# A change to a kernel

A Trainium2 kernel in raw Bass. Each change is traced through the code before it is run; then its result is given, and at the end why.

## The inputs

From the reference program:

~~~python
D_MODEL = 1024
BATCH = 1
SEQ = 128
DEPTH = 2
DEC_BATCH = 1
DEC_SEQ = 256
PAST_LEN = 128
GRID_W = 64
EPS = 1e-6
NEG_BIG = -1e30
ATTN_QBLK = 128
A_HEADS = 4
A_DIM = 32
ROPE_BASE = 10000.0
B_HEADS = 4
B_DK = 64
B_DV = 64
B_CHUNK = 32
C_HEADS = 4
C_DIM = 64
NA_WIN_H = 8
NA_WIN_W = 16
NA_QW = 16
NA_KW = NA_QW + NA_WIN_W
D_GROUPS = 4
D_GROUP_DIM = 64
A_W = A_HEADS * 2 * A_DIM
B_KW = B_HEADS * B_DK
B_VW = B_HEADS * B_DV
C_W = C_HEADS * C_DIM
D_W = D_GROUPS * D_GROUP_DIM
MIX_W = A_W + B_VW + C_W + D_W
PROJ_SPLITS = (A_W, A_W, A_W, B_KW, B_KW, B_KW, B_VW, B_VW, C_W, C_W, C_W, D_W)
PROJ_W = 3 * A_W + 3 * B_KW + 2 * B_VW + 3 * C_W + D_W
N_EXPERTS = 16
N_GROUPS = 4
TOP_K = 2
D_EXPERT = 512
kernel_name = "hybrid_dit_prefix_step"
_drawn_inputs = setup_inputs
def setup_inputs(seed: int = 0) -> dict:
    key = jax.random.key(seed)
    ks = jax.random.split(key, 26)
    f32 = jnp.float32
    nrm = lambda k, shape, s: jax.random.normal(k, shape, f32) * s
    return {
        "x_prompt": nrm(ks[0], (BATCH, SEQ, D_MODEL), 1.0),
        "x_sample": nrm(ks[1], (DEC_BATCH, DEC_SEQ, D_MODEL), 1.0),
        "cache_diff_k": nrm(ks[2], (DEC_BATCH, DEPTH, A_HEADS, PAST_LEN, 2 * A_DIM), 1.0),
        "cache_diff_v": nrm(ks[3], (DEC_BATCH, DEPTH, A_HEADS, PAST_LEN, 2 * A_DIM), 1.0),
        "cache_na_k": nrm(ks[4], (DEC_BATCH, DEPTH, C_HEADS, PAST_LEN, C_DIM), 1.0),
        "cache_na_v": nrm(ks[5], (DEC_BATCH, DEPTH, C_HEADS, PAST_LEN, C_DIM), 1.0),
        "state_hgrn": nrm(ks[6], (DEC_BATCH, DEPTH, 2, B_HEADS, B_DK, B_DV), 0.5),
        "c": nrm(ks[7], (DEC_BATCH, D_MODEL), 1.0),
        "c_ctx": nrm(ks[8], (D_MODEL,), 1.0),
        "norm1_g": 1.0 + nrm(ks[9], (DEPTH, D_MODEL), 0.05),
        "norm2_g": 1.0 + nrm(ks[10], (DEPTH, D_MODEL), 0.05),
        "ada_w": nrm(ks[11], (DEPTH, D_MODEL, 6 * D_MODEL), 0.5 * D_MODEL ** -0.5),
        "ada_b": nrm(ks[12], (DEPTH, 6 * D_MODEL), 0.02),
        "w_in": nrm(ks[13], (DEPTH, D_MODEL, PROJ_W), D_MODEL ** -0.5),
        "w_out": nrm(ks[14], (DEPTH, MIX_W, D_MODEL), MIX_W ** -0.5),
        "diff_lambda": nrm(ks[15], (DEPTH, 4, A_DIM), 0.1),
        "diff_subln_g": 1.0 + nrm(ks[16], (DEPTH, 2 * A_DIM), 0.05),
        "hgrn_lb_logits": nrm(ks[17], (DEPTH, 2, B_KW), 0.5),
        "hgrn_norm_g": 1.0 + nrm(ks[18], (DEPTH, B_DV), 0.05),
        "na_rpb": nrm(ks[19], (DEPTH, C_HEADS, 2 * NA_WIN_H - 1, 2 * NA_WIN_W - 1), 0.5),
        "router_w": nrm(ks[20], (D_MODEL, N_EXPERTS), D_MODEL ** -0.5),
        "router_b": nrm(ks[21], (N_EXPERTS,), 0.01),
        "moe_w_gate": nrm(ks[22], (DEPTH, N_EXPERTS, D_MODEL, D_EXPERT), D_MODEL ** -0.5),
        "moe_w_up": nrm(ks[23], (DEPTH, N_EXPERTS, D_MODEL, D_EXPERT), D_MODEL ** -0.5),
        "moe_w_down": nrm(ks[24], (DEPTH, N_EXPERTS, D_EXPERT, D_MODEL), D_EXPERT ** -0.5),
        "final_norm_g": 1.0 + nrm(ks[25], (D_MODEL,), 0.05),
    }
def setup_inputs(seed=0):
    import zlib
    import numpy as np
    out = dict(_drawn_inputs(seed))
    spreads = {}
    factors = {'state_hgrn': 8.0, 'hgrn_norm_g': 4.049}
    for name, (base, spread) in spreads.items():
        noise = np.random.default_rng([zlib.crc32(name.encode()), seed]).standard_normal(out[name].shape)
        drawn = base * np.exp(spread * noise) if base else spread * noise
        out[name] = __import__('jax').numpy.asarray(drawn.astype(out[name].dtype))
    for name, factor in factors.items():
        out[name] = (out[name] * factor).astype(out[name].dtype)
    return out
~~~

## The kernel

This version passes the check below. Parts that the changes do not touch are left out, as marked.

~~~python
import math
from contextlib import ExitStack
import numpy as np
import concourse.bass as bass
from concourse import mybir
F32 = mybir.dt.float32
U32 = mybir.dt.uint32
ALU = mybir.AluOpType
ACT = mybir.ActivationFunctionType
AX = mybir.AxisListType.X
P = 128
D = 1024
KC = D // P
L = 2
NT = 3
T = NT * P
H = 4
HP = 2
GRID_W = 64
EPS = 1e-6
NE = 16
FE = 512
FC = FE // P
BANKS = 8
SLOTS = 4
ESLOTS = 6
BLK = 4096
LEVELS = [64, 32, 16, 8, 4, 2, 1]
NLEV = len(LEVELS)
GRAM = NLEV + 1
DCOLS = 2 * NLEV * P + 4 * P + 2
TINY = 2.0 ** -60
RPB_H, RPB_W = 15, 31
RPER = 2 * GRID_W - 1
ADA_FIRST = [0, 1, 2, 3]
ADA_REST = list(range(4, 12))
# ... lines 37 to 49 stand in the diff
PRE = [[("ada", 0, j) for j in ADA_FIRST if l == 0] + [("win", l, j) for j in WIN_ORDER] + [("ada", m, j) for m, j in BETWEEN[l]]
       + [("wout", l, j) for j in range(2)] + [("ada", m, j) for m, j in AHEAD[l]] for l in range(L)]
# ... lines 52 to 57 left out
    for blk, slot in list(zip(PRE[l], MIX_SLOTS[l])) + [(("expert", l, q), EXPERT_SLOTS[l][q % ESLOTS]) for q in range(3 * NE)]:
# ... lines 59 to 71 left out
UNITS = [(t, hp) for t in range(NT) for hp in range(HP)]
# ... lines 73 to 87 left out
    kind = what[0]
    if kind in ("cq", "ck", "cvdu"):
# ... lines 90 to 126 left out
def place_jobs():
    place, n, uses = {}, 0, [0] * BANKS
    for l in range(L):
# ... lines 130 to 134 left out
        if AHEAD[l]:
            b = EJOBS.index("u")
            uses[b] += 1
# ... lines 138 to 144 stand in the diff
            place[("cm", l, n_cm // 2, n_cm % 2)] = (b, uses[b])
    return place
def hybrid_step(nc, x_prompt, x_sample, cache_diff_k, cache_diff_v, cache_na_k, cache_na_v, state_hgrn, ada_w, ada_b,
# ... lines 148 to 151 left out
    with ExitStack() as ctx:
        def sb(name, shape, dt=F32):
            return ctx.enter_context(nc.sbuf_tensor(name, shape, dt))
        def sem(name):
            return ctx.enter_context(nc.semaphore(name))
# ... lines 157 to 160 left out
        big = sb("big", [P, 7168])
        dbuf = sb("dbuf", [P, 2 * DCOLS])
        bbuf = sb("bbuf", [P, 3852])
        attT = sb("attT", [P, len(UNITS) * 2, P])
# ... lines 165 to 175 left out
        lst = sb("lst", [P, NE, 4], U32)
        lsto = sb("lsto", [P, 4], U32)
# ... lines 178 to 185 stand in the diff
            v = buf[:, at:at + int(np.prod(shape))]
            if len(shape) == 1:
                return v
            return v.rearrange(f"p ({' '.join(names)}) -> p {' '.join(names)}", **dict(zip(names, shape)))
        def strided(v, offset, *dims):
            return bass.AP(v.tensor, v.offset + offset, [list(v.ap[0])] + [list(d) for d in dims])
# ... lines 192 to 204 left out
        ybuf = carve(big, NT * D, 2, D)
        sS = carve(big, NT * D + 2 * D, FE)
        zb = carve(big, NT * D + 2 * D + FE, FE)
        sU = carve(big, NT * D + 2 * D + 2 * FE, FE)
        def by_chunk(v):
            return v.rearrange("p (c q) -> p q c", c=FC)
        def in_rows(v):
            return v.rearrange("p (q c) -> p q c", c=FC)
# ... lines 213 to 217 left out
        late = carve(bbuf, NT * D, LATE, NT, P)
        fin = ring[:, SLOTS - 1, 0:D]
        junk = carve(big, 2 * NT * D, D)
        qT = carve(bbuf, 0, HP, T)
        kT = carve(bbuf, HP * T, 2, HP, T)
# ... lines 223 to 228 stand in the diff
        F = carve(dbuf, 4 * HP * T, 2, HP, T)
        dec = [dbuf[:, u * DCOLS:(u + 1) * DCOLS] for u in range(2)]
# ... lines 231 to 234 left out
        akT = carve(slot3, 8 * T, HP, 4 * P)
        squares = carve(mprod[:, :, :].rearrange("p a b -> p (a b)"), 0, NT, 256)
# ... lines 237 to 242 stand in the diff
        lamt = carve(mflat, 0, L, 4, 32)
        Ud = carve(hT[:, :, :].rearrange("p a b -> p (a b)"), 0, 2, 768)
# ... lines 245 to 247 left out
        def cst(*shape):
            v = carve(const, o[0], *shape)
            o[0] += int(np.prod(shape))
            return v
# ... lines 252 to 260 left out
        tri = cst(P)
        eidx, erow, ridx = cst(NE), cst(NE), cst(MAXOV)
# ... lines 263 to 268 stand in the diff
        par_lb = carve(par, 2 * L * KC + 48 * L, L, 4)
# ... lines 270 to 291 left out
        rtr_at = [0]
        def rtr(*shape):
            v = carve(attT[:, :, :].rearrange("p a b -> p (a b)"), rtr_at[0], *shape)
            rtr_at[0] += int(np.prod(shape))
            return v
# ... lines 297 to 301 left out
        eqv, oh1, oh2, rest, slotc = (rtr(NT * 4, 4) for _ in range(5))
        both, tmp3 = strided(oh1, 0, [NT * NE, 2], [NE, NT], [1, NE]), rtr(2, NT, NE)
        slotf = rtr(NT, 2)
        place6, kept = rtr(2 * NT), rtr(2 * NT)
# ... lines 306 to 312 stand in the diff
        den = rtr(NT)
        gates = rtr(NT, NE)
        full = [sem(f"bank{b}_filled") for b in range(BANKS)]
        free = [sem(f"bank{b}_read_out") for b in range(BANKS)]
        landed = [sem(f"slot{s}_landed") for s in range(ESLOTS)]
        d_x, d_const, d_par, d_row, d_out = (sem(n) for n in ("x_landed", "consts_landed", "params_landed", "rows_landed", "outputs_stored"))
        d_st, d_y = sem("scan_states_stored"), sem("y_stored")
        d_tabs, d_nk = sem("masks_and_records_landed"), sem("new_keys_stored")
        d_skew = sem("skew_rows_written")
        d_hrow = sem("hidden_rows_stored")
        s_inpl, s_lst = sem("slot_columns_ready"), sem("slot_lists_ready")
        d_yr = [sem(f"expert_rows_landed{t}") for t in range(NT)]
# ... lines 325 to 330 stand in the diff
                                        "table_cleared", "slots_scattered", "blocks_again", "slots_ready", "table_ready", "vector_step")} for l in range(L)]
        table = nc.dram_tensor("slot_table", (NE * T, 4), U32, kind="Internal").ap()
        hrow = nc.dram_tensor("hidden_rows", (T, D), F32, kind="Internal").ap()
        yrow = nc.dram_tensor("expert_rows", (2 * T, D), F32, kind="Internal").ap()
        skew = nc.dram_tensor("skew_rows", (L * H * RPB_H, GRID_W, RPER), F32, kind="Internal").ap()
        d_cache, d_state, d_bias, d_fin = (sem(n) for n in ("cache_landed", "state_landed", "bias_landed", "final_gain_landed"))
        ch_dve, ch_act, ch_pool = (sem(n) for n in ("vector_step", "scalar_step", "pool_step"))
        s_expc, s_sc, s_lbl, s_lbe = (sem(n) for n in ("exp_c_ready", "silu_c_ready", "init_exponents_ready", "init_exps_ready"))
        s_ss, s_xn = (sem(n) for n in ("sumsq_ready", "xnorm_ready"))
        s_mod, s_e, s_f, s_lf = (sem(n) for n in ("modulation_ready", "exp_z_ready", "forget_ready", "log_forget_ready"))
        s_diff, s_dec, s_X = (sem(n) for n in ("exponents_ready", "decays_ready", "operands_ready"))
        s_rope, s_bias, s_mx, s_pr, s_w = (sem(n) for n in ("rope_done", "bias_masked", "neg_max_ready", "c_latent_probs_ready", "weights_ready"))
        s_pss, s_psd, s_post = (sem(n) for n in ("sub_meansq_ready", "sub_deviations_ready", "subnorm_ready"))
        s_rows, s_half, s_up = sem("modulation_blocks_read"), sem("up_halves_copied"), sem("up_halves_added")
        s_yh = sem("result_halves_copied")
# ... lines 346 to 350 left out
        def begin(pe, job, i=0):
            b, nth = bank(job, i)
            if place[job][1] > 1:
                pe.wait_ge(free[b], nth - 1)
            return ps[:, b, :]
        def place_of(job):
            return ps[:, bank(job)[0], :]
        def ready(eng, job, i=0):
            b, nth = bank(job, i)
            eng.wait_ge(full[b], nth)
            return ps[:, b, :]
        def moved(eng, job, i=0):
            b, nth = bank(job, i)
            eng.wait_ge(free[b], nth)
        def release(eng, ins, job, i=0):
            b, nth = bank(job, i)
            ins.then_inc(free[b], 1)
            eng.wait_ge(free[b], nth)
# ... lines 369 to 374 left out
        def block_read(sp, blk):
            if blk[0] == "ada":
# ... lines 377 to 392 stand in the diff
            t, hp = UNITS[u]
# ... lines 394 to 400 left out
            at = NLEV * 2 * P
# ... lines 402 to 407 left out
        def gate_of(e):
            at = slice(e, e + 1) if isinstance(e, int) else bass.ds(e, 1)
            return lst[:, at, 2].bitcast(F32)
# ... lines 411 to 419 left out
        def _(sp):
            sp.dma_start(par[:, :], params).then_inc(d_par, 16)
            def overflow_weights(l):
# ... lines 423 to 425 left out
                with sp.If(n_ov > 0):
                    for q in range(3, ESLOTS):
                        blk = ("expert", l, q)
                        sp.wait_ge(landed[SLOT_OF[blk]], 16 * NTH[blk])
                    sp.wait_ge(o_["table_ready"], 1)
                    with sp.Fori(0, n_ov) as r:
# ... lines 432 to 436 left out
                        sp.wait_ge(o_["tensor"], 4 * r + 4)
# ... lines 438 to 446 stand in the diff
                for i_n, blk in enumerate(ISSUE[l]):
                    kind, m, j = blk
# ... lines 449 to 489 left out
        def _(pool):
            n_pool = [0]
            def step(ins):
                n_pool[0] += 1
                ins.then_inc(ch_pool, 1)
                pool.wait_ge(ch_pool, n_pool[0])
# ... lines 496 to 506 left out
            for l in range(L):
# ... lines 508 to 551 left out
                for h in range(H):
                    for qt in range(2):
                        for r2 in range(2):
                            at = ((l * H + h) * RPB_H + 7 - 2 * qt - r2) * GRID_W * RPER + GRID_W - 1
# ... lines 556 to 591 left out
                    ins.then_inc(s_post, 1)
# ... lines 593 to 599 stand in the diff
                pool.wait_ge(s_lst, 2 * l + 2)
# ... lines 601 to 603 left out
                with pool.If(n_ov > 0):
# ... lines 605 to 613 left out
                    with pool.Fori(0, n_ov) as r:
                        row = pool.value_load(ovt[0:1, bass.ds(r + (1 + MAXOV), 1)], min_val=0, max_val=(NE - 1) * T + 3 * CAP)
                        pool.dma_start(lsto[0:CAP, :], table[bass.ds(row, CAP)]).then_inc(o_["list_landed"], 16)
                        pool.wait_ge(o_["list_landed"], 16 * r + 16)
                        pool.sem_inc(pool_passed, 1)
                        pool.indirect_dma_start(xov[0:CAP, :], None, hrow, bass.IndirectOffsetOnAxis(lsto[0:CAP, 0:1], 0)).then_inc(o_["gathered"], 16)
# ... lines 620 to 624 left out
                        pool.sem_inc(pool_passed, 1)
# ... lines 626 to 638 stand in the diff
            pool.wait_ge(d_st, 16 * HP * 2 * L)
        @block.scalar
        def _(act):
            n_act = [0]
            def step(ins):
                n_act[0] += 1
                ins.then_inc(ch_act, 1)
                act.wait_ge(ch_act, n_act[0])
            def apart(ins):
                n_act[0] += 1
                ins.then_inc(ch_act, 1)
# ... lines 650 to 711 left out
            for l in range(L):
# ... lines 713 to 838 left out
                act.activation(score, logit, ACT.Exp, scale=-1.0).then_inc(s_re, 1)
# ... lines 840 to 873 stand in the diff
                def first_picks(t):
                    act.wait_ge(d_yr[t], 32 * (l + 1))
                    act.activation(yr[0][:, t, :], yr[0][:, t, :], ACT.Copy, scale=kept[:, t:t + 1]).then_inc(s_kept, 1)
# ... lines 877 to 879 left out
                with act.If(n_ov > 0):
                    with act.Fori(0, n_ov) as r:
                        act.wait_ge(o_["tensor"], 4 * r + 2)
                        act.activation(sS[0:CAP], ps[0:CAP, 2, :], ACT.Silu).then_inc(o_["scalar"], 1)
# ... lines 884 to 890 stand in the diff
                    for e in range(EXP_PER_BODY):
# ... lines 892 to 897 left out
        def _(dve):
            n_dve = [0]
            def step(ins):
                n_dve[0] += 1
                ins.then_inc(ch_dve, 1)
                dve.wait_ge(ch_dve, n_dve[0])
            def apart(ins):
                n_dve[0] += 1
                ins.then_inc(ch_dve, 1)
# ... lines 907 to 1041 left out
            for l in range(L):
# ... lines 1043 to 1236 left out
                dve.tensor_tensor(inplace, places[:, 0:CAP].unsqueeze(1).broadcast_to([P, 2 * NT, CAP]),
                                  place6.unsqueeze(2).broadcast_to([P, 2 * NT, CAP]), ALU.is_equal).then_inc(s_inpl, 1)
                release(dve, dve.tensor_tensor(posn, p[:, 0:NT * NE].rearrange("p (t e) -> p t e", t=NT),
# ... lines 1240 to 1280 stand in the diff
                with dve.If(n_ov > 0):
                    n_own = [0]
                    def own(ins):
                        n_own[0] += 1
                        ins.then_inc(o_["vector_step"], 1)
                        dve.wait_ge(o_["vector_step"], n_own[0])
# ... lines 1287 to 1294 left out
                    def over_experts(v):
                        return v.unsqueeze(1).broadcast_to([P, MAXOV, NE])
                    own(dve.tensor_tensor(mat, over_experts(pexc), rb, ALU.is_le))
                    own(dve.tensor_tensor(mat2, over_experts(pin), rb, ALU.is_gt))
                    own(dve.tensor_tensor(mat, mat, mat2, ALU.mult))
# ... lines 1300 to 1306 stand in the diff
                    own(dve.tensor_copy(ovt[0:1, 1:1 + MAXOV], oeid[0:1, :]))
                    dve.tensor_copy(ovt[0:1, 1 + MAXOV:1 + 2 * MAXOV], orow[0:1, :]).then_inc(o_["table_ready"], 1)
                    dve.wait_ge(o_["slots_ready"], 1)
                    dve.wait_ge(o_["table_ready"], 1)
                    with dve.Fori(0, n_ov) as r:
# ... lines 1312 to 1322 left out
                        sub(dve.tensor_copy(zTg.rearrange("p a b -> p (a b)"), ps[:, 4, 0:FC * CAP]), 3)
                        dve.wait_ge(o_["tensor"], 4 * r + 4)
# ... lines 1325 to 1335 stand in the diff
                step(dve.tensor_tensor(late[0:CAP].rearrange("p j t c -> p (j t) c"), places[0:CAP].unsqueeze(1).broadcast_to([CAP, LATE * NT, P]),
                                       tokf[0:CAP].rearrange("p j t -> p (j t)").unsqueeze(2).broadcast_to([CAP, LATE * NT, P]), ALU.is_equal))
# ... lines 1338 to 1372 left out
        def _(pe):
# ... lines 1374 to 1377 left out
            def fill(ins, job, i=0):
                ins.then_inc(full[bank(job, i)[0]], 1)
# ... lines 1380 to 1429 left out
            for l in range(L):
# ... lines 1431 to 1515 left out
                            kw = {"tile_position": (r.start, 0)} if m == "A" else {}
# ... lines 1517 to 1702 left out
                def turn_rows(i, es):
                    pe.wait_ge(d_g[es % 2], i * (16 * EXP_PER_BODY // 2) + 16 * (NE // 2 * l + es // 2 + 1))
                    for b in range(2):
                        turn(f"xt{b}", i * EXP_PER_BODY + es, [xg[0:CAP, es % 2, k * P:(k + 1) * P] for k in range(4 * b, 4 * b + 4)])
                def quarter(p, g, a, w, start, stop):
                    return pe.matmul(p[QT * g:QT * (g + 1), :], a, w, start=start, stop=stop, tile_position=(0, QT * g))
# ... lines 1709 to 1715 stand in the diff
                            blk = ("expert", l, 3 * (EXP_PER_BODY + es) + {"a": -1, "u": 0, "dn1": 1}[kind])
                            per_body = 3 * EXP_PER_BODY // ESLOTS
                            pe.wait_ge(landed[SLOT_OF[blk]], i * (16 * per_body) + 16 * (NTH[blk] - per_body))
                        return slot_of(SLOT_OF[blk]).rearrange("p (k n) -> p k n", k=kc)
# ... lines 1720 to 1761 stand in the diff
                with pe.If(n_ov > 0):
# ... lines 1763 to 1766 left out
                    with pe.Fori(0, n_ov) as r:
# ... lines 1768 to 1773 left out
                        wg, wu = (ring[:, q, :].rearrange("p (k n) -> p k n", k=KC) for q in range(2))
# ... lines 1775 to 1797 left out
                for e in range(EXP_PER_BODY):
                    expert(NBODY - 1, e, next_=(e < EXP_PER_BODY - 1))
# ... lines 1800 to 1818 stand in the diff
def constants():
# ... lines 1820 to 1822 left out
    parts = [np.eye(P)]
# ... lines 1824 to 1841 left out
    parts.append(np.tile(np.array([4.0, 3.0, 2.0, 1.0]), (P, 1)))
    parts.append(np.triu(np.ones((P, P)), 1))
    parts += [np.tile(v.astype(np.float64), (P, 1)) for v in (np.arange(NE), np.arange(NE) * T, np.arange(MAXOV))]
    parts.append((np.arange(P)[:, None] % 32 == np.arange(NE)[None]).astype(np.float64))
    parts.append(np.full((P, 1), EPS))
# ... lines 1847 to 1852 stand in the diff
    tok, k = np.arange(T), np.arange(2)
# ... lines 1854 to 1894 left out
~~~

## The check

Each version is built for the chip and then run in the instruction-level simulator with its race detector on. The run must end, and the outputs must be finite and agree with the reference within bounds. A version can fail by a data race, a semaphore race, a deadlock, NaN or inf, wrong values, a read of memory that it has not written, or a refusal by the build. The simulator fills memory that was never written with NaN and refuses most reads of bytes that still belong to an earlier tile.

## Change 1, to the kernel above

~~~diff
--- before.py
+++ after.py
@@ -37,13 +37,32 @@
 WIN_ORDER = [2, 0, 1, 3, 4, 5]
 EXP_PER_BODY = 4
 CAP = 96
-MAXOV = 7
+SMALL = 64
+FIXED = 2
+CAPS = [CAP] * 2 + [SMALL] * 2 + [CAP] * 10 + [SMALL] * 2
+RANKS = NE - FIXED
+NLARGE = CAPS[FIXED:].count(CAP)
+RANK_OF = [CAPS[FIXED:at].count(CAPS[at]) + (0 if CAPS[at] == CAP else NLARGE) for at in range(FIXED, NE)]
+MAXOV = 9
 QT = 32
 NOWHERE = 1 << 20
 EMPTY = 1024
 EJOBS = ["xt0", "xt1", "zt", "a", "dn0", "dn1", "u"]
 NBODY = NE // EXP_PER_BODY
 LATE = 2
+assert sorted(RANK_OF) == list(range(RANKS)) and RANK_OF[-LATE:] == list(range(RANKS - LATE, RANKS))
+LARGE_ONLY = ("u", "dn1")
+def uses_before(kind, e):
+    if kind == "small":
+        return sum(c == SMALL for c in CAPS[:e])
+    return sum(c == CAP for c in CAPS[:e]) if kind in LARGE_ONLY else e
+def use_of(kind, i, es):
+    if isinstance(i, int):
+        return uses_before(kind, i * EXP_PER_BODY + es)
+    per_body = uses_before(kind, 2 * EXP_PER_BODY) - uses_before(kind, EXP_PER_BODY)
+    return i * per_body + (uses_before(kind, EXP_PER_BODY + es) - per_body)
+def cap_of(i, es):
+    return CAPS[i * EXP_PER_BODY + es] if isinstance(i, int) else CAPS[EXP_PER_BODY + es]
 HELD = [4, None]
 BETWEEN = [[(l, j) for j in ADA_REST] for l in range(L)]
 AHEAD = [[(l + 1, j) for j in ADA_FIRST if l + 1 < L] for l in range(L)]
@@ -138,7 +157,7 @@
             place[("mod", group(*AHEAD[l][-1]))] = (b, uses[b])
         for b, kind in enumerate(EJOBS):
             place[(kind, l)] = (b, uses[b] + 1)
-            uses[b] += NE
+            uses[b] += uses_before(kind, NE)
         for n_cm, kind in enumerate(("xt0", "xt1", "a", "u", "zt", "dn0")):
             b = EJOBS.index(kind)
             uses[b] += 1
@@ -178,8 +197,9 @@
         pay = sb("pay", [P, NT, 2, 4], U32)
         slotu = sb("slotu", [P, NT, 2], U32)
         ovt = sb("ovt", [1, 1 + 2 * MAXOV], mybir.dt.int32)
+        ordt = sb("ordt", [1, RANKS], mybir.dt.int32)
         rtmp = sb("rtmp", [P, 512])
-        small = sb("small", [P, 226])
+        small = sb("small", [P, 200])
         ps = ctx.enter_context(nc.psum_tensor("ps", [P, BANKS, 512], F32))
         def carve(buf, at, *shape):
             names = "abcde"[:len(shape)]
@@ -223,6 +243,9 @@
         C2 = carve(bbuf, 3 * HP * T, HP, NT, 258)
         inplace = carve(bbuf, 20 * P, 2 * NT, CAP)
         record = carve(bbuf, 20 * P + 2 * NT * CAP, 2 * NT, 3, NE)
+        moved_lists = carve(bbuf, 0, RANKS, 3, RANKS)
+        lists = carve(bbuf, 3 * RANKS * RANKS, 3 * NE)
+        picked = carve(bbuf, 3 * RANKS * RANKS + 3 * NE, RANKS, 3)
         oA, oB, oC = (tok[:, :, c:c + 256] for c in (AQ, BV, AK))
         Z = carve(dbuf, 0, 2, HP, T)
         E = carve(dbuf, 2 * HP * T, 2, HP, T)
@@ -237,6 +260,12 @@
         xg = carve(dbuf, 0, 2, D)
         hTg = carve(dbuf, 2 * D, 2, KC, CAP)
         zTg = carve(dbuf, 2 * D + 2 * KC * CAP, FC, CAP)
+        def rows_turned(at, cap):
+            return carve(dbuf, 2 * D + at * KC * CAP, KC, cap)
+        def turned_rows(p, cap):
+            return p[:, 0:4 * CAP].rearrange("p (a b) -> p a b", a=4)[:, :, 0:cap]
+        def products_turned(cap):
+            return carve(dbuf, 2 * D + 2 * KC * CAP, FC, cap)
         mflat = mprod[:, :, :].rearrange("p a b -> p (a b)")
         rows2 = carve(dbuf, 2 * D + 2 * KC * CAP + FC * CAP, 512)
         rows = rtmp[:, :]
@@ -263,6 +292,7 @@
         fold16 = cst(NE)
         eps = cst(1)
         places, known = cst(P), cst(2 * NT, 2)
+        rank_at = cst(RANKS)
         assert o[0] == consts.shape[1]
         par_g1, par_g2 = carve(par, 0, L, KC), carve(par, L * KC, L, KC)
         par_ab = carve(par, 2 * L * KC, L, 48)
@@ -306,7 +336,12 @@
         tokf = rtr(LATE, NT)
         posn, selm = rtr(NT, NE), rtr(NT, NE)
         cnt, novv, pin, pexc, ex2 = (rtr(NE) for _ in range(5))
-        mat, mat2 = rtr(MAXOV, NE), rtr(MAXOV, NE)
+        above_at = rtr_at[0]
+        above = rtr(RANKS, RANKS)
+        perm_at = rtr_at[0]
+        perm = rtr(RANKS, RANKS)
+        mat, mat2 = (carve(attT[:, :, :].rearrange("p a b -> p (a b)"), at, MAXOV, NE) for at in (above_at, perm_at))
+        key, erank, over, order, is_late = rtr(RANKS), rtr(NE), rtr(NE), rtr(RANKS), rtr(NE)
         oeid, orow = rtr(MAXOV), rtr(MAXOV)
         m1, m2, gsc, gsel = (rtr(NT * 4) for _ in range(4))
         gm = rtr(NT)
@@ -325,6 +360,7 @@
         d_g = [sem(f"gathered{i}") for i in range(2)]
         d_sc = [sem(f"expert_rows_stored{i}") for i in range(2)]
         s_sel, s_nov = (sem(n) for n in ("choices_ready", "overflow_count_ready"))
+        s_order, s_perm, s_silu = (sem(n) for n in ("expert_order_ready", "ordered_lists_ready", "small_silu_ready"))
         s_late, s_kept, d_init = sem("late_rows_known"), sem("rows_of_kept_picks"), sem("expert_rows_first_written")
         sync_passed, pool_passed = sem("sync_passed"), sem("pool_passed")
         ov = [{k: sem(f"ov{l}_{k}") for k in ("weights_landed", "tensor", "vector", "scalar", "list_landed", "gathered", "stored",
@@ -377,16 +413,26 @@
                 sp.wait_ge(s_rows, MOD_ORDER.index(blk[1:]) + 1)
             elif blk[0] == "expert":
                 kind, e = queued(blk[2])
-                ready(sp, (kind, blk[1]), e)
+                kind = read_by(kind, e)
+                ready(sp, (kind, blk[1]), uses_before(kind, e))
             else:
                 ready(sp, last_job[blk])
         def queued(q):
             if q < 2:
                 return ("a", "u")[q], 0
+            if q in (5, 7):
+                return ("dn1", 1) if q == 5 else ("a", 2)
             if q == 3 * NE - 1:
                 return "dn1", NE - 1
             e, kind = divmod(q + 1, 3)
             return ("a", "u", "dn1")[kind], e - (kind == 2)
+        def read_by(kind, e):
+            if CAPS[e] == CAP:
+                return kind
+            return "dn0" if kind == "dn1" else "a"
+        def product_of(l, i, es):
+            kind = "u" if cap_of(i, es) == CAP else "a"
+            return (kind, l), use_of(kind, i, es)
         def queue_place(kind, e):
             return next(q for q in range(3 * NE) if queued(q) == (kind, e))
         def exponents(eng, step, l, u):
@@ -438,9 +484,16 @@
                         sp.sem_inc(sync_passed, 1)
                     for q in range(3, ESLOTS):
                         expert_block(l, q, o_["blocks_again"])
+            held = {}
             def expert_block(l, j, landed_):
                 kind_, e_ = queued(j)
                 view, kc = {"a": (moe_w_gate, KC), "u": (moe_w_up, KC), "dn1": (moe_w_down, FC)}[kind_]
+                if e_ >= FIXED:
+                    if (l, e_) not in held:
+                        if e_ == FIXED:
+                            sp.wait_ge(s_order, l + 1)
+                        held[l, e_] = sp.value_load(ordt[0:1, e_ - FIXED:e_ - FIXED + 1], min_val=FIXED, max_val=NE - 1)
+                    e_ = held[l, e_]
                 sp.dma_start(slot_of(SLOT_OF["expert", l, j]).rearrange("p (k n) -> p k n", k=kc),
                              view[l].rearrange("e (p k) n -> e p k n", p=P)[e_]).then_inc(landed_, 16)
             for l in range(L):
@@ -593,7 +646,8 @@
                 pool.wait_ge(d_hrow, 16 * NT * (l + 1))
                 pool.wait_ge(s_lst, 2 * l + 1)
                 def gather(e):
-                    pool.indirect_dma_start(xg[0:CAP, e % 2, :], None, hrow, bass.IndirectOffsetOnAxis(lst[0:CAP, e, 0:1], 0),
+                    cap = CAPS[e]
+                    pool.indirect_dma_start(xg[0:cap, e % 2, :], None, hrow, bass.IndirectOffsetOnAxis(lst[0:cap, e, 0:1], 0),
                                             bounds_check=T - 1, oob_is_err=False).then_inc(d_g[e % 2], 16)
                 gather(0)
                 gather(1)
@@ -626,13 +680,17 @@
                 for e in range(NE + 1):
                     if e + 2 < NE:
                         ready(pool, ("xt1", l), e)
+                        if e + 2 == FIXED:
+                            pool.wait_ge(s_perm, l + 1)
                         gather(e + 2)
                     if l == 0 and e == 1:
                         pool.wait_ge(d_init, 32)
                     if 0 < e <= NE - LATE:
+                        cap = CAPS[e - 1]
                         moved(pool, ("dn0", l), e - 1)
-                        moved(pool, ("dn1", l), e - 1)
-                        pool.indirect_dma_start(yrow, bass.IndirectOffsetOnAxis(lst[0:CAP, e - 1, 1:2], 0), ybuf[0:CAP, (e - 1) % 2, :], None,
+                        if cap == CAP:
+                            moved(pool, ("dn1", l), uses_before("dn1", e - 1))
+                        pool.indirect_dma_start(yrow, bass.IndirectOffsetOnAxis(lst[0:cap, e - 1, 1:2], 0), ybuf[0:cap, (e - 1) % 2, :], None,
                                                 bounds_check=2 * T - 1, oob_is_err=False).then_inc(d_sc[(e - 1) % 2], 16)
                 if l == L - 1:
                     pool.dma_start(fin, final_norm_g.partition_broadcast(P)).then_inc(d_fin, 16)
@@ -840,34 +898,41 @@
                 hidden_rows(l, 2)
                 gate_copy(l, 1)
                 act.wait_ge(s_lst, 2 * l + 2)
-                def turned_out(e, at):
+                def turned_out(e, at, cap):
                     p = ready(act, ("xt1", l), e)
-                    release(act, act.activation(hTg[:, at, 4:8, :].rearrange("p a b -> p (a b)"), p[:, 0:4 * CAP], ACT.Copy), ("xt1", l), e)
+                    release(act, act.activation(rows_turned(at, cap)[:, 4:8, :], turned_rows(p, cap), ACT.Copy), ("xt1", l), e)
                 def expert(i, es, first=False, last=False, next_=True):
                     e = i * EXP_PER_BODY + es
                     if not last:
                         p = ready(act, ("a", l), e)
                         if not first:
-                            moved(act, ("u", l), e - 1)
-                        act.activation(by_chunk(sS)[0:CAP], in_rows(p)[0:CAP], ACT.Silu)
-                        release(act, act.activation(by_chunk(sU)[2 * QT:CAP], in_rows(p)[CAP:P], ACT.Copy), ("a", l), e)
+                            moved(act, *product_of(l, i, es - 1))
+                        if cap_of(i, es) == CAP:
+                            act.activation(by_chunk(sS)[0:CAP], in_rows(p)[0:CAP], ACT.Silu)
+                            release(act, act.activation(by_chunk(sU)[2 * QT:CAP], in_rows(p)[CAP:P], ACT.Copy), ("a", l), e)
+                        else:
+                            act.activation(by_chunk(sS)[0:SMALL], in_rows(p)[SMALL:P], ACT.Silu).then_inc(s_silu, 1)
                     if not first:
-                        p = ready(act, ("zt", l), e - 1)
-                        release(act, act.activation(zTg.rearrange("p a b -> p (a b)"), p[:, 0:FC * CAP], ACT.Copy), ("zt", l), e - 1)
+                        p, cap = ready(act, ("zt", l), e - 1), cap_of(i, es - 1)
+                        release(act, act.activation(products_turned(cap), turned_rows(p, cap), ACT.Copy), ("zt", l), e - 1)
                     if last:
                         act.wait_ge(s_late, l + 1)
                         first_picks(0)
                         first_picks(1)
                     if next_:
-                        turned_out(e + 1, (es + 1) % 2)
-                    if not last:
-                        p = ready(act, ("u", l), e)
+                        turned_out(e + 1, (es + 1) % 2, cap_of(i, es + 1))
+                    if not last and cap_of(i, es) == CAP:
+                        p = ready(act, ("u", l), use_of("u", i, es))
                         act.activation(by_chunk(sU)[0:2 * QT], in_rows(p)[2 * QT:P], ACT.Copy).then_inc(s_half, 1)
                     if not first:
                         p = ready(act, ("dn0", l), e - 1)
                         stored(act, l, i, es - 1)
-                        act.activation(ybuf[0:CAP, (es - 1) % 2, 0:512], p[0:CAP], ACT.Copy)
-                        release(act, act.activation(ybuf[2 * QT:CAP, (es - 1) % 2, 512:1024], p[CAP:P], ACT.Copy), ("dn0", l), e - 1)
+                        if cap_of(i, es - 1) == CAP:
+                            act.activation(ybuf[0:CAP, (es - 1) % 2, 0:512], p[0:CAP], ACT.Copy)
+                            release(act, act.activation(ybuf[2 * QT:CAP, (es - 1) % 2, 512:1024], p[CAP:P], ACT.Copy), ("dn0", l), e - 1)
+                        else:
+                            act.activation(ybuf[0:SMALL, (es - 1) % 2, 0:512], p[0:SMALL], ACT.Copy)
+                            release(act, act.activation(ybuf[0:SMALL, (es - 1) % 2, 512:1024], p[SMALL:P], ACT.Copy), ("dn0", l), e - 1)
                     if last:
                         first_picks(2)
                         act.activation(rneg[:, 0, :], eps, ACT.Sqrt)
@@ -884,7 +949,7 @@
                         act.wait_ge(o_["stored"], 16 * r + 16)
                 if AHEAD[l]:
                     rows_out(group(*AHEAD[l][-1]), rows2)
-                turned_out(0, 0)
+                turned_out(0, 0, CAPS[0])
                 for e in range(EXP_PER_BODY):
                     expert(0, e, first=(e == 0))
                 with act.Fori(1, NBODY - 1) as i:
@@ -1240,41 +1305,67 @@
                                        erow.unsqueeze(1).broadcast_to([P, NT, NE]), ALU.add), ("pos", l))
                 p = ready(dve, ("cnt", l))
                 release(dve, dve.tensor_copy(cnt, p[:, 0:NE]), ("cnt", l))
-                step(dve.tensor_scalar(novv, cnt, float(CAP), None, ALU.is_gt))
-                step(dve.tensor_scalar(ex2, cnt, float(2 * CAP), None, ALU.is_gt))
-                step(dve.tensor_tensor(novv, novv, ex2, ALU.add))
-                step(dve.tensor_scalar(ex2, cnt, float(3 * CAP), None, ALU.is_gt))
-                step(dve.tensor_tensor(novv, novv, ex2, ALU.add))
+                step(dve.scalar_tensor_tensor(out=key, in0=cnt[:, FIXED:NE], scalar=float(NE), in1=eidx[:, FIXED:NE], op0=ALU.mult, op1=ALU.subtract))
+                step(dve.tensor_tensor(above, key.unsqueeze(1).broadcast_to([P, RANKS, RANKS]), key.unsqueeze(2).broadcast_to([P, RANKS, RANKS]),
+                                       ALU.is_gt))
+                apart(dve.memset(erank[:, 0:FIXED], 0.0))
+                step(dve.tensor_reduce(erank[:, FIXED:NE], above, AX, ALU.add))
+                p = ready(dve, ("lst", l))
+                dve.tensor_scalar(lst[0:CAP, 0:FIXED, 0], p[0:CAP, 0:FIXED], float(EMPTY), None, ALU.add).then_inc(s_lst, 1)
+                release(dve, dve.tensor_copy(lists[0:CAP], p[0:CAP, 0:3 * NE]), ("lst", l))
+                step(dve.tensor_scalar(over, erank, float(NLARGE), float(SMALL - CAP), ALU.is_lt, ALU.mult))
+                step(dve.scalar_tensor_tensor(out=over, in0=cnt, scalar=-float(SMALL), in1=over, op0=ALU.add, op1=ALU.add))
+                step(dve.tensor_scalar(novv, over, 0.0, None, ALU.is_gt))
+                for n in range(1, 3):
+                    step(dve.scalar_tensor_tensor(out=novv, in0=over, scalar=float(n * CAP), in1=novv, op0=ALU.is_gt, op1=ALU.add))
                 step(dve.tensor_tensor_scan(pin, ones[:, 0:NE], novv, 0.0, ALU.mult, ALU.add))
                 dve.tensor_copy(ovt[0:1, 0:1], pin[0:1, NE - 1:NE]).then_inc(s_nov, 1)
-                p = ready(dve, ("lst", l))
-                dve.tensor_scalar(lst[0:CAP, :, 0], p[0:CAP, 0:NE], float(EMPTY), None, ALU.add).then_inc(s_lst, 1)
-                step(dve.tensor_scalar(lst[0:CAP, :, 1], p[0:CAP, NE:2 * NE], float(EMPTY), None, ALU.add))
-                release(dve, dve.tensor_copy(lst[0:CAP, :, 2].bitcast(F32), p[0:CAP, 2 * NE:3 * NE]), ("lst", l))
-                dve.engine_nop().then_inc(s_lst, 1)
-                def turned_out(e, at):
+                step(dve.tensor_scalar(lst[0:CAP, 0:FIXED, 1], lists[0:CAP, NE:NE + FIXED], float(EMPTY), None, ALU.add))
+                dve.tensor_copy(lst[0:CAP, 0:FIXED, 2].bitcast(F32), lists[0:CAP, 2 * NE:2 * NE + FIXED]).then_inc(s_lst, 1)
+                def in_order():
+                    step(dve.tensor_tensor(perm, rank_at.unsqueeze(2).broadcast_to([P, RANKS, RANKS]),
+                                           erank[:, FIXED:NE].unsqueeze(1).broadcast_to([P, RANKS, RANKS]), ALU.is_equal))
+                    step(dve.tensor_tensor(above, perm, eidx[:, FIXED:NE].unsqueeze(1).broadcast_to([P, RANKS, RANKS]), ALU.mult))
+                    step(dve.tensor_reduce(order, above, AX, ALU.add))
+                    dve.tensor_copy(ordt[0:1, :], order[0:1, :]).then_inc(s_order, 1)
+                    step(dve.tensor_tensor(moved_lists[0:CAP], strided(lists[0:CAP], FIXED, [0, RANKS], [NE, 3], [1, RANKS]),
+                                           strided(perm[0:CAP], 0, [RANKS, RANKS], [0, 3], [1, RANKS]), ALU.mult))
+                    step(dve.tensor_reduce(picked[0:CAP], moved_lists[0:CAP], AX, ALU.add))
+                    step(dve.tensor_scalar(lst[0:CAP, FIXED:NE, 0:2], picked[0:CAP, :, 0:2], float(EMPTY), None, ALU.add))
+                    dve.tensor_copy(lst[0:CAP, FIXED:NE, 2].bitcast(F32), picked[0:CAP, :, 2]).then_inc(s_perm, 1)
+                    dve.wait_ge(s_perm, l + 1)
+                def turned_out(e, at, cap):
                     p = ready(dve, ("xt0", l), e)
-                    release(dve, dve.tensor_copy(hTg[:, at, 0:4, :].rearrange("p a b -> p (a b)"), p[:, 0:4 * CAP]), ("xt0", l), e)
+                    release(dve, dve.tensor_copy(rows_turned(at, cap)[:, 0:4, :], turned_rows(p, cap)), ("xt0", l), e)
                 def expert(i, es, first=False, last=False, next_=True):
                     e = i * EXP_PER_BODY + es
                     if next_:
-                        turned_out(e + 1, (es + 1) % 2)
-                    if not last:
-                        p = ready(dve, ("u", l), e)
-                        dve.wait_ge(s_half, i * EXP_PER_BODY + NE * l + es + 1)
+                        turned_out(e + 1, (es + 1) % 2, cap_of(i, es + 1))
+                    if not last and cap_of(i, es) == SMALL:
+                        p = ready(dve, ("a", l), e)
+                        dve.wait_ge(s_silu, use_of("small", i, es) + uses_before("small", NE) * l + 1)
+                        ready(dve, ("zt", l), e - 1)
+                        out, silu = (v.rearrange("p (c q) -> p c q", c=FC)[0:SMALL] for v in (zb, sS))
+                        release(dve, dve.scalar_tensor_tensor(out=out, in0=silu, scalar=gate_of(e)[0:SMALL], in1=p.rearrange("p (q c) -> p c q", c=FC)[0:SMALL],
+                                                              op0=ALU.mult, op1=ALU.mult), ("a", l), e)
+                    elif not last:
+                        n_u = use_of("u", i, es)
+                        p = ready(dve, ("u", l), n_u)
+                        dve.wait_ge(s_half, n_u + uses_before("u", NE) * l + 1)
                         dve.tensor_tensor(sU.rearrange("p (c q) -> p c q", c=FC)[0:2 * QT], sU.rearrange("p (c q) -> p c q", c=FC)[0:2 * QT],
                                           p.rearrange("p (q c) -> p c q", c=FC)[0:2 * QT], ALU.add).then_inc(s_up, 1)
-                        dve.wait_ge(s_up, i * EXP_PER_BODY + NE * l + es + 1)
+                        dve.wait_ge(s_up, n_u + uses_before("u", NE) * l + 1)
                         moved(dve, ("a", l), e)
                         release(dve, dve.scalar_tensor_tensor(out=zb[0:CAP], in0=sS[0:CAP], scalar=gate_of(e)[0:CAP], in1=sU[0:CAP],
-                                                              op0=ALU.mult, op1=ALU.mult), ("u", l), e)
-                    if not first:
-                        p = ready(dve, ("dn1", l), e - 1)
+                                                              op0=ALU.mult, op1=ALU.mult), ("u", l), n_u)
+                    if not first and cap_of(i, es - 1) == CAP:
+                        n_dn = use_of("dn1", i, es - 1)
+                        p = ready(dve, ("dn1", l), n_dn)
                         stored(dve, l, i, es - 1)
                         half = ybuf[0:2 * QT, (es - 1) % 2, 512:1024]
                         dve.tensor_copy(half, p[2 * QT:P]).then_inc(s_yh, 1)
-                        dve.wait_ge(s_yh, i * EXP_PER_BODY + NE * l + es)
-                        release(dve, dve.tensor_tensor(half, half, p[0:2 * QT], ALU.add), ("dn1", l), e - 1)
+                        dve.wait_ge(s_yh, n_dn + uses_before("dn1", NE) * l + 1)
+                        release(dve, dve.tensor_tensor(half, half, p[0:2 * QT], ALU.add), ("dn1", l), n_dn)
                 o_ = ov[l]
                 dve.wait_ge(s_nov, l + 1)
                 n_ov = dve.value_load(ovt[0:1, 0:1], min_val=0, max_val=MAXOV)
@@ -1300,7 +1391,9 @@
                     own(dve.tensor_tensor(mat2, mat, over_experts(eidx), ALU.mult))
                     own(dve.tensor_reduce(oeid, mat2, AX, ALU.add))
                     own(dve.tensor_tensor(mat2, rb, over_experts(pexc), ALU.subtract))
-                    own(dve.tensor_scalar(mat2, mat2, float(CAP), float(CAP), ALU.mult, ALU.add))
+                    own(dve.tensor_scalar(mat2, mat2, float(CAP), None, ALU.mult))
+                    own(dve.tensor_tensor(mat2, mat2, over_experts(cnt), ALU.add))
+                    own(dve.tensor_tensor(mat2, mat2, over_experts(over), ALU.subtract))
                     own(dve.tensor_tensor(mat2, mat2, over_experts(erow), ALU.add))
                     own(dve.tensor_tensor(mat2, mat2, mat, ALU.mult))
                     own(dve.tensor_reduce(orow, mat2, AX, ALU.add))
@@ -1325,11 +1418,14 @@
                         sub(dve.tensor_copy(ybuf[0:CAP, 0, :], ps[0:CAP, 5:7, :].rearrange("p a b -> p (a b)")), 4)
                         dve.wait_ge(o_["stored"], 16 * r + 16)
                 dve.wait_ge(s_lst, 2 * l + 2)
-                turned_out(0, 0)
+                turned_out(0, 0, CAPS[0])
+                in_order()
                 if AHEAD[l]:
                     modulation(group(*AHEAD[l][-1]))
-                step(dve.tensor_tensor(kept, strided(oh1, NE - 2, [NE, 2 * NT]), strided(oh1, NE - 1, [NE, 2 * NT]), ALU.add))
-                step(dve.scalar_tensor_tensor(out=kept, in0=place6, scalar=float(CAP), in1=kept, op0=ALU.is_lt, op1=ALU.mult))
+                step(dve.tensor_scalar(is_late, erank, float(RANKS - LATE), None, ALU.is_ge))
+                step(dve.tensor_tensor(tmp3, both, is_late.unsqueeze(1).unsqueeze(1).broadcast_to([P, 2, NT, NE]), ALU.mult))
+                step(dve.tensor_reduce(kept, tmp3.rearrange("p k t e -> p (k t) e"), AX, ALU.add))
+                step(dve.scalar_tensor_tensor(out=kept, in0=place6, scalar=float(CAPS[-1]), in1=kept, op0=ALU.is_lt, op1=ALU.mult))
                 dve.tensor_scalar(kept, kept, -1.0, 1.0, ALU.mult, ALU.add).then_inc(s_late, 1)
                 for t in range(NT):
                     step(dve.tensor_scalar(tokf[0:CAP, :, t], lst[0:CAP, NE - LATE:NE, 0], -float(P * t), None, ALU.add))
@@ -1709,7 +1805,7 @@
                 def expert(i, es, first=False, last=False, next_=True):
                     e = i * EXP_PER_BODY + es
                     def block(kind, back, kc):
-                        if first or last:
+                        if isinstance(i, int):
                             blk = ("expert", l, queue_place(kind, e - back))
                             pe.wait_ge(landed[SLOT_OF[blk]], 16 * NTH[blk])
                         else:
@@ -1720,42 +1816,49 @@
                     if not last:
                         for b in range(2):
                             moved(pe, (f"xt{b}", l), e)
-                        h = hTg[:, es % 2, :, :]
+                        large = cap_of(i, es) == CAP
+                        h = rows_turned(es % 2, cap_of(i, es))
                         wg = block("a", 0, KC)
                         wu = block("u", 0, KC)
                         p = begin(pe, ("a", l), e)
                         for k in range(KC):
                             for g in range(4):
-                                third = min(g, 2)
-                                ins = quarter(p, g, h[:, k, QT * third:QT * (third + 1)], (wg if g < 3 else wu)[:, k, :], k == 0, k == KC - 1)
+                                third = min(g, 2) if large else g % 2
+                                w = wu if g == 3 or (not large and g < 2) else wg
+                                ins = quarter(p, g, h[:, k, QT * third:QT * (third + 1)], w[:, k, :], k == 0, k == KC - 1)
                         fill(ins, ("a", l), e)
                     if not first:
-                        moved(pe, ("u", l), e - 1)
+                        moved(pe, *product_of(l, i, es - 1))
                         turn("zt", e - 1, [zb[0:CAP, f * P:(f + 1) * P] for f in range(FC)])
                     if next_:
                         turn_rows(i, es + 1)
-                    if not last:
-                        p = begin(pe, ("u", l), e)
+                    if not last and large:
+                        n_u = use_of("u", i, es)
+                        p = begin(pe, ("u", l), n_u)
                         for k in range(KC // 2):
                             for g in range(4):
                                 third, kk = g % 2, k + (KC // 2) * (g // 2)
                                 ins = quarter(p, g, h[:, kk, QT * third:QT * (third + 1)], wu[:, kk, :], k == 0, k == KC // 2 - 1)
-                        fill(ins, ("u", l), e)
+                        fill(ins, ("u", l), n_u)
                     if not first:
+                        before_large = cap_of(i, es - 1) == CAP
+                        z = products_turned(cap_of(i, es - 1))
                         w = block("dn1", 1, FC)
                         moved(pe, ("zt", l), e - 1)
                         p = begin(pe, ("dn0", l), e - 1)
                         for f in range(FC):
                             for g in range(4):
-                                third, b = min(g, 2), g // 3
-                                ins = quarter(p, g, zTg[:, f, QT * third:QT * (third + 1)], w[:, f, b * 512:(b + 1) * 512], f == 0, f == FC - 1)
+                                third, b = (min(g, 2), g // 3) if before_large else (g % 2, g // 2)
+                                ins = quarter(p, g, z[:, f, QT * third:QT * (third + 1)], w[:, f, b * 512:(b + 1) * 512], f == 0, f == FC - 1)
                         fill(ins, ("dn0", l), e - 1)
-                        p = begin(pe, ("dn1", l), e - 1)
+                    if not first and before_large:
+                        n_dn = use_of("dn1", i, es - 1)
+                        p = begin(pe, ("dn1", l), n_dn)
                         for f in range(FC // 2):
                             for g in range(4):
                                 third, ff = g % 2, f + (FC // 2) * (g // 2)
-                                ins = quarter(p, g, zTg[:, ff, QT * third:QT * (third + 1)], w[:, ff, 512:1024], f == 0, f == FC // 2 - 1)
-                        fill(ins, ("dn1", l), e - 1)
+                                ins = quarter(p, g, z[:, ff, QT * third:QT * (third + 1)], w[:, ff, 512:1024], f == 0, f == FC // 2 - 1)
+                        fill(ins, ("dn1", l), n_dn)
                 o_ = ov[l]
                 pe.wait_ge(s_nov, l + 1)
                 n_ov = pe.value_load(ovt[0:1, 0:1], min_val=0, max_val=MAXOV)
@@ -1800,19 +1903,18 @@
                 expert(NBODY, 0, last=True, next_=False)
                 def returned(t, j):
                     for b in range(2):
-                        ins = pe.matmul(place_of(("cm", l, t, b)), late[0:CAP, j, t, :], ybuf[0:CAP, j, b * 512:(b + 1) * 512],
+                        cap = CAPS[NE - LATE + j]
+                        ins = pe.matmul(place_of(("cm", l, t, b)), late[0:cap, j, t, :], ybuf[0:cap, j, b * 512:(b + 1) * 512],
                                         start=(j == 0), stop=(j == LATE - 1))
                         if j == LATE - 1:
                             fill(ins, ("cm", l, t, b))
-                for kind in ("dn0", "dn1"):
-                    moved(pe, (kind, l), NE - 2)
+                moved(pe, ("dn0", l), NE - 2)
                 for t in range(NT):
                     for b in range(2):
                         begin(pe, ("cm", l, t, b))
                     returned(t, 0)
                     if t == 0:
-                        for kind in ("dn0", "dn1"):
-                            moved(pe, (kind, l), NE - 1)
+                        moved(pe, ("dn0", l), NE - 1)
                     returned(t, 1)
                 if l < L - 1:
                     keep_running(9)
@@ -1847,6 +1949,7 @@
     parts.append(np.tile(np.arange(P, dtype=np.float64), (P, 1)))
     token = np.arange(T).reshape(NT, P)
     parts.append(np.stack([np.stack([token - EMPTY, 2 * token + k - EMPTY], -1) for k in range(2)]).transpose(2, 0, 1, 3))
+    parts.append(np.tile(np.array(RANK_OF, np.float64), (P, 1)))
     return np.concatenate([p.reshape(P, -1) for p in parts], 1).astype(np.float32)
 def slot_words():
     empty = np.tile(np.array([0, NOWHERE, 0, 0], np.uint32), (P, NE * T // P))
~~~

### Trace

**Step 1. The hunks, in order.**
- Constants: `CAPS` by list position, `SMALL = 64`, `FIXED = 2`, `MAXOV` 7→9; helpers `uses_before`, `use_of`, `cap_of`.
- `place_jobs`: the use counts of the banks of `u` and `dn1` grow by `uses_before(kind, NE)`, not by `NE`.
- Buffers: `ordt`, `small` 226→200; views `moved_lists`, `lists`, `picked` in `bbuf`; `rows_turned`, `turned_rows`, `products_turned`; constant `rank_at`; `above`, `perm`, `key`, `erank`, `over`, `order`, `is_late` in `attT`; `mat`, `mat2` alias `above`, `perm`.
- Semaphores `s_order`, `s_perm`, `s_silu`.
- Sync: `block_read` picks its job by capacity; `queued` swaps entries 5 and 7; the expert index comes from `ordt`.
- Pool: gathers and scatters of `cap` rows; `s_perm` before position 2.
- Scalar, Vector, Tensor: small experts use bank `a` only and `dn0` only.
- Vector also computes the order, the overflow count and the late mask.
- Combine: `returned` uses `cap` rows; the waits on `dn1` go.

**Step 2. Tables by hand.** `CAPS` is 96 at positions 0, 1; 64 at 2, 3; 96 at 4 to 13; 64 at 14, 15. `NLARGE` is 10. `RANK_OF` is 10, 11, 0 to 9, 12, 13, so both asserts hold. Large uses total 12, and `uses_before("dn1", e)` is 2 at e = 3 and 4, 5 at e = 7, 6 at e = 8.

**Step 3. Ordering the lists.** Can anything read list rows 2 to 15 early? `gather(2)` is behind `pool.wait_ge(s_perm, l + 1)`, and the first weight load with `e_ >= FIXED` is behind `sp.wait_ge(s_order, l + 1)`. `queued(3..5)` now yields experts 1, 1, 1, so the overflow reload never needs `ordt`. The key `16*cnt - eidx` is distinct per expert, so `perm` is a permutation. `moved_lists`, `lists` and `picked` take 588 + 48 + 42 = 678 columns, below `inplace` at 2560. `mat` needs 144 columns of the 196 in `above`, and `in_order` rewrites `above` and `perm` after the overflow branch in the same vector stream. Closed as far as printed; the other users of `bbuf`'s head are left out.

**Step 4. Small expert, first body (positions 2, 3).** Tensor fills `a`: groups 0, 1 take `wu`, groups 2, 3 take `wg`. Scalar reads partitions 64 to 127 and increments `s_silu`. Vector waits for `use_of("small", 0, 2) + 0 + 1` = 1, reads partitions 0 to 63, writes `zb`, and releases `a`. Do Scalar and Vector meet in one PSUM bank? The quadrants differ, and `s_silu` orders them anyway. Rows 64 to 95 of `zb` and `xg` are stale but written by experts 0 and 1, and their transposes are dropped by `[:, :, 0:cap]`. `product_of(l, 0, 2)` gives `("a", 2)`, which Vector releases after writing `zb`. This body is ordered.

**Step 5. The rolled body.** `with act.Fori(1, NBODY - 1) as i:` with `NBODY = 4` gives trips 1 and 2, since body 3 is issued as `expert(NBODY - 1, e, ...)`. In the loop `i` is not an int, so `cap_of` returns `CAPS[EXP_PER_BODY + es]`. For es = 0 to 3 that is 96, which suits experts 4 to 11. For the next expert, es + 1 = 4 gives `CAPS[8]` = 96, and both 8 and 12 are large.

**Step 6. The previous expert at es = 0.** The calls are `cap_of(i, es - 1)` and `product_of(l, i, es - 1)` with es − 1 = −1. `CAPS[4 - 1]` is 64. Trip 1 looks back at expert 3, which is small: right. Trip 2 looks back at expert 7, whose capacity is 96: the emitted code still treats it as small. Does a different branch rescue trip 2? One emitted body serves both trips, and `cap_of` is resolved while it is emitted, so no.

**Step 7. Tensor and Vector at the start of trip 2.** Trip 1, es = 3 handles expert 7 as large. Vector waits for `("u", 5)`, then `s_half`, adds into `sU`, and writes `zb[0:CAP]`, releasing `u`. Tensor in trip 2, es = 0 fills `a` for expert 8 and then executes `moved(pe, *product_of(...))`, which is `("a", 4i - 1)` = `("a", 7)`. For a large expert, `a` is released by Scalar's copy into `sU`, before Vector's product. `turn("zt", 7, [zb[0:CAP, ...]])` then reads `zb`.

Does another wait order that read after Vector's write? `begin(a, 8)` needs the same release of `a(7)`. `moved xt0(8)` is met by Vector's `turned_out(8)`, which precedes the product. The bank of `zt` waits at most for Scalar's release of use 6, issued before `s_half` of expert 7. The `d_g` wait covers the gather of expert 8, issued at pool trip 6, which had waited only for old uses. None follows Vector's write, so write and read of `zb` are unordered.

**Step 8. Scalar at the same point.** It also executes `moved(act, "a", 7)`, its own release, and then writes `sS` for expert 8. Vector's product of expert 7 reads `sS`. The old code waited for `("u", e - 1)`; that order is gone for this trip. A second race.

**Step 9. What follows.** In trip 2, es = 0 `before_large` is False, so Tensor does not fill `dn1` use 5, and Vector skips it. At es = 1 the use is `4*2 + (2 - 4)` = 6, whose `begin` needs the release of use 5. Only uses 0 to 4 were released, so Tensor stops for ever. Sync's wait on `dn1` use 5 for expert 7's block would stop too. Rows 64 to 95 of expert 7 would also be lost.

**Step 10. Remaining places.** Body 3 and `expert(NBODY, 0, last=True)` have int `i`, so `cap_of(3, -1)` is 96 and `cap_of(4, -1)` is 64, both right. The late mask `erank >= 12` matches positions 14 and 15. The space left in `small` cannot be formed, and the page facts do not settle how many registers `held` may keep.

**Step 11. Weighing.** The fault is certain: the second rolled trip mistakes expert 7 for a small one. Three effects follow: unordered `zb`, unordered `sS`, and the missing `dn1` use. The unordered accesses come at es = 0, and the hang one expert later. With the race detector on, the forecast is that the data race is met first, with a hang behind it if the race goes unreported.

Verdict before the run: it fails with a data race (chance of passing: 4 in 100).

### Result

The version failed with a data race.

~~~text
RaceCondition: Single-core race (core 0)
READ(big) without proper synchronization with prior op WRITE(big) which is DVE instruction #590, but this READ is only synchronized with DVE instructions through #588.
Prior Instruction I-4974 : DVE TensorScalarPtr out=[dt.float32@big_set+5632:[[7168, 96], [1, 512]]] in=[dt.float32@big_set+5120:[[7168, 96], [1, 512]], dt.float32@lst_set:R[DVE_tmp_4983][[64, 96], [4, 1]], dt.float32@big_set+6144:[[7168, 96], [1, 512]]] op0=AluOpType.mult reverse0=False op1=AluOpType.mult reverse1=False apply_transpose=False is_tensor_scalar_addr=False is_scalar_tensor_tensor=True is_tensor_tensor_scan=False negate_second_output=False  update:S[bank6_read_out]++1
Current Instruction I-8327 :  PE Matmult wait:S[bank2_read_out]>=R[PE_tmp_8290] out=[dt.float32@ps_set+1024:[[4096, 128], [1, 96]]] in=[dt.float32@const_set:[[2304, 96], [1, 96]], dt.float32@big_set+5632:[[7168, 96], [1, 128]]] start_tensor_calc=True stop_tensor_calc=True is_transpose=True tile_size=(128, 128) tile_position=(0, 0) 
~~~

## Trying a fix

Steps 6 and 7 found this: Vector's product #590 writes `zb` (`big` column 5632), updating `bank6_read_out` for `u`; Tensor's transpose waits on `bank2_read_out` for `zt` and is ordered only through #588. `CAPS` must make positions 3 and 7 agree in the shared body.

~~~diff
--- before.py
+++ after.py
@@ -40,5 +40,5 @@
 SMALL = 64
 FIXED = 2
-CAPS = [CAP] * 2 + [SMALL] * 2 + [CAP] * 10 + [SMALL] * 2
+CAPS = [CAP] * 2 + [SMALL] + [CAP] * 10 + [SMALL] * 3
 RANKS = NE - FIXED
 NLARGE = CAPS[FIXED:].count(CAP)
@@ -52,4 +52,5 @@
 LATE = 2
 assert sorted(RANK_OF) == list(range(RANKS)) and RANK_OF[-LATE:] == list(range(RANKS - LATE, RANKS))
+assert all(CAPS[at] == CAPS[at + EXP_PER_BODY] for at in range(EXP_PER_BODY - 1, NE - 2 * EXP_PER_BODY + 1))
 LARGE_ONLY = ("u", "dn1")
 def uses_before(kind, e):
~~~

Small positions become 2, 13, 14 and 15, so positions 3 to 12 are large and both rolled trips see the same neighbours. `u` and `dn1` uses for experts 3 and 7 become 2 and 6, matching `use_of`. Ten large ranks, four small ones and both late ranks stay, so overflow capacity is unchanged. The remaining risk is a hidden fault after the second trip, in the combine or in layer 1, where left-out lines matter. Chance of passing: 82 in 100.

The patched version gave wrong values.

~~~text
output 0 (1, 128, 1024): relative error 1.143e-06 (under 2e-2 is asked for); farthest at (0, 0, 139): 3.3640859127044678 for 3.3640756607055664
output 1 (1, 256, 1024): relative error 5.642e-02 (under 2e-2 is asked for); farthest at (0, 210, 665): 3.161886215209961 for 1.6200001239776611
output 2 (1, 2, 4, 128, 64): relative error 9.328e-07 (under 2e-2 is asked for); farthest at (0, 1, 0, 54, 52): 3.928184747695923 for 3.928192138671875
output 3 (1, 2, 4, 128, 64): relative error 9.357e-07 (under 2e-2 is asked for); farthest at (0, 0, 2, 110, 14): -3.4661688804626465 for -3.4661622047424316
output 4 (1, 2, 4, 128, 64): relative error 9.343e-07 (under 2e-2 is asked for); farthest at (0, 1, 2, 20, 15): -2.515004873275757 for -2.514997959136963
output 5 (1, 2, 4, 128, 64): relative error 9.318e-07 (under 2e-2 is asked for); farthest at (0, 0, 0, 92, 33): -3.86540150642395 for -3.865410089492798
[cut]
~~~

### A second try, on top of the first

The run ended without the reported race, so the first fault is gone and another one that it hid now shows. Output 1 differs by 5.642e-02, while the five other outputs shown agree near 1e-06; the message is cut there. For a small expert Vector multiplies partitions 0 to 63, the up product, by Silu of partitions 64 to 127, which must be the gate product. Groups 2 and 3 should therefore both take `wg`. The added line `w = wu if g == 3 or (not large and g < 2) else wg` gives group 3 `wu` whatever `large` is. Partitions 96 to 127, list rows 32 to 63, then hold up, and their result is built from Silu(up) times up. Rows 0 to 31 stay right; likely the exact outputs rest on those and on large experts. The group choice must depend on capacity. In the small down product, `g % 2` and `g // 2` already divide the rows and columns correctly.

~~~diff
--- before.py
+++ after.py
@@ -1826,5 +1826,5 @@
                             for g in range(4):
                                 third = min(g, 2) if large else g % 2
-                                w = wu if g == 3 or (not large and g < 2) else wg
+                                w = wu if (g == 3 if large else g < 2) else wg
                                 ins = quarter(p, g, h[:, k, QT * third:QT * (third + 1)], w[:, k, :], k == 0, k == KC - 1)
                         fill(ins, ("a", l), e)
~~~

Small experts now get up in groups 0 and 1 and gate in groups 2 and 3; large experts keep gate in 0 to 2 and up in 3. Only an operand changes, with no new instruction, wait or use count, and both weight blocks are already waited for, so the last run's clean ordering should hold. Recounting the order, overflow offsets and late mask shows no second numeric slip; one in left-out code or the cut outputs remains possible. Chance of passing: 93 in 100.

The patched version passed the check.

The check passes, so the run confirms the placement and the group choice together; the patched version was not run on a chip. The first try's run had already cleared the race, and the second hunk alone was not run. Both hunks cure their faults: no wait is added, and four small positions remain, one moved from 3 to 13. The added assert only guards the table; no run tested it alone.

## Why change 1 failed

`cap_of` returns `CAPS[EXP_PER_BODY + es]` for a loop register, and one emitted body serves trips 1 and 2. A branch chosen from the table, and the wait emitted with it, is therefore right only if the entry fits every trip, neighbours included. This follows from the code. Before the change every expert had one capacity, and `moved(pe, ("u", l), e - 1)` waited for Vector's release after its write of `zb`.

The second rule is that each group's operand must suit the partitions from which its product is read. Before the change no small case existed, so `(wg if g < 3 else wu)` needed no test of capacity.

The Trainium skill's architecture page says that engines synchronise only through semaphores. A chip could transpose a stale `zb`, and would stop at the skipped `dn1` use (not run).

The trace in hindsight. The forecast was right. Steps 6 and 7 decided it, and they hold.

Step 3 is false in "experts 1, 1, 1": `queued(4)` is `("dn1", 0)`, so they are 1, 0, 1, all below `FIXED`.

Step 4 is false in "groups 2, 3 take `wg`": `g == 3` comes first in the `or`, so group 3 takes `wu`. The wrong values missed there showed in the first try's run, and are gone in the patched version.

The `sS` race of step 8 and the hang of step 9 recount correctly but never showed in a run; the patched version has neither. Step 3 left other users of `bbuf` to left-out lines, and step 10 the space in `small`.

To carry over. When per-iteration shapes become a table read inside a rolled loop, compare the table entry used with the true one for every trip, the look-back at es − 1 and look-ahead at es + 1 included. When a condition gains a second case, evaluate it for every group in both cases.
